# A change to a kernel

A Trainium2 kernel in raw Bass. Each change is traced through the code before it is run; then its result is given, and at the end why.

## The inputs

From the reference program:

~~~python
D_MODEL = 2048
BATCH = 1
SEQ = 256
DEPTH = 1
SSM_WIDTH = D_MODEL // 2
SSM_GROUP = 16
SSM_GROUPS = SSM_WIDTH // SSM_GROUP
SSM_STATE = 64
DT_MIN = 0.001
DT_MAX = 0.1
ATTN_HEADS = 8
HEAD_DIM = 128
ATTN_WIDTH = ATTN_HEADS * HEAD_DIM
MOBA_BLOCK = 256
MOBA_TOPK = 3
Q_BLOCK = 128
REL_BUCKETS = 32
REL_MAX_DIST = 128
D_FF = 4 * D_MODEL
N_MOD = 6
EPS = 1e-6
NEG_INF = -1e30
IN_WIDTH = SSM_WIDTH + 3 * ATTN_WIDTH + 2 * D_MODEL
D_RNN = 2048
N_RNN_BLOCKS = 8
RNN_BLOCK = D_RNN // N_RNN_BLOCKS
CONV_WIDTH = 4
LRU_C = 8.0
N_Q_HEADS = 32
N_KV_HEADS = 4
HEAD_DIM_2 = 64
Q_GROUP = N_Q_HEADS // N_KV_HEADS
WINDOW = 128
ATTN_BLOCK = 128
ROPE_THETA = 10000.0
D_FF_2 = 4 * D_MODEL
RMS_EPS = 1e-6
NEG_INF_2 = -1e30
IN_SPLITS = (D_RNN, D_RNN, N_Q_HEADS * HEAD_DIM_2, N_KV_HEADS * HEAD_DIM_2, N_KV_HEADS * HEAD_DIM_2, D_MODEL, D_MODEL)
IN_OFFSETS = tuple(int(o) for o in np.cumsum(IN_SPLITS)[:-1])
D_IN = int(sum(IN_SPLITS))
_drawn_inputs = setup_inputs
def setup_inputs(seed=0):
    out = dict(first_inputs(seed))
    for name, value in second_inputs(seed + 1).items():
        if name != "x":
            out[name + "_2"] = value
    return out
def setup_inputs(seed=0):
    import zlib
    import numpy as np
    out = dict(_drawn_inputs(seed))
    spreads = {}
    factors = {'rel_bias': 2.681,
     'norm_mix_g': 8.0,
     'ssm_a_re': 64.0,
     'ssm_a_im': 64.0,
     'ssm_log_dt': 64.0,
     'ssm_b_re': 64.0,
     'ssm_b_im': 64.0,
     'ssm_c_re': 64.0,
     'ssm_c_im': 64.0,
     'b_glu': 35.349,
     'norm_mlp_g': 5.078,
     'b_rg_a_2': 61.472,
     'b_rg_x_2': 8.0,
     'attn_sinks_2': 4.004,
     'conv_b_2': 3.519}
    for name, (base, spread) in spreads.items():
        noise = np.random.default_rng([zlib.crc32(name.encode()), seed]).standard_normal(out[name].shape)
        drawn = base * np.exp(spread * noise) if base else spread * noise
        out[name] = __import__('jax').numpy.asarray(drawn.astype(out[name].dtype))
    for name, factor in factors.items():
        out[name] = (out[name] * factor).astype(out[name].dtype)
    return out
~~~

## The kernel

This version passes the check below. Parts that the changes do not touch are left out, as marked.

~~~python
from contextlib import ExitStack
import math
import numpy as np
import concourse.bass as bass
from concourse import mybir
from concourse.alu_op_type import AluOpType as ALU
F32 = mybir.dt.float32
F32R = mybir.dt.float32r
I32 = mybir.dt.int32
ACT = mybir.ActivationFunctionType
AX = mybir.AxisListType.X
P = 128
T = 256
# ... lines 14 to 19 left out
NADA = 64
STAGES = 8
# ... lines 22 to 30 stand in the diff
MAGIC = 12582912.0
TWO_PI = 2.0 * math.pi
# ... lines 33 to 45 left out
def constants():
    ident = np.eye(P, dtype=np.float32)
# ... lines 48 to 56 left out
    part = np.zeros((P, 4), np.float32)
# ... lines 58 to 62 left out
    return {"c_ident": ident, "c_hot": hot, "c_neg": neg, "c_part": part, "c_flip": ident[::-1], "c_mask": mask, "c_same": np.tile(np.eye(32, dtype=np.float32), (4, 4)),
# ... lines 64 to 67 left out
    def one(self):
        self.n += 1
        return self.n
class Points:
    def __init__(self, sem, *names):
        self.sem = sem
        self.value = {name: i + 1 for i, name in enumerate(names)}
    def at(self, name):
        return self.sem, self.value[name]
# ... lines 77 to 89 left out
    def __init__(self, name, i, first, units, nk, operand, ready, freed, by_token=False):
        self.name, self.i, self.first, self.units, self.nk = name, i, first, units, nk
# ... lines 92 to 116 left out
def program(nc, ctx, I, out, scr_x, scr_b):
    def sb(name, shape, dt=F32):
        return ctx.enter_context(nc.sbuf_tensor(name, shape, dt))
    def sem(name):
        return ctx.enter_context(nc.semaphore(name))
# ... lines 122 to 125 left out
    with nc.sbuf_tensor("RF", [P, 16384], F32) as RF:
        pass
    R = sb("R", [P, 16384], F32R)
    F = sb("F", [P, 24576])
    ident = sb("ident", [P, P])
    ones = sb("ones", [P, P])
    cols = sb("cols", [P, 480])
    mod = sb("mod", [P, 96])
    der = sb("der", [P, 16, 16])
    part = sb("part", [P, 4])
# ... lines 136 to 138 left out
    aacc = sb("aacc", [P, 1024])
    PS = ctx.enter_context(nc.psum_tensor("PS", [P, 8, 512], F32))
    def fv(off, n):
        return F[:, off:off + n]
    def f3(off, k, n=T):
        return F[:, off:off + k * n].rearrange("p (k n) -> p k n", k=k)
    w2 = lambda n: I[n].rearrange("o a b -> (o a) b")
    rows = lambda n: I[n].rearrange("o (k p) -> (o k) p", p=P)
# ... lines 147 to 158 stand in the diff
    ct = F[:, CT:CT + 2048].rearrange("p (c f s) -> p c f s", c=2, f=8)
    ffr = F[:, FFR:FFR + 2048].rearrange("p (r n) -> p r n", r=2)
    C_C, C_G1, C_BADA = 0, 16, 32
    C_GM, C_GF, C_SD, C_BG = 128, 144, 160, 168
    C_PRE, C_POST, C_MPRE, C_MPOST, C_LAM = 176, 192, 208, 224, 240
    C_CW, C_CB, C_BA, C_BX = 256, 320, 336, 352
# ... lines 165 to 167 left out
    cact, A1, A2, hbg, spc, hba, hbx, eps = (dcol(i) for i in range(8))
    th_c, lam9, lam10, lamz, lamz2, lamq, eps2, gfp = dcol(8), dcol(9), dcol(10), dcol(11), dcol(12), dcol(13), dcol(14, 1), dcol(15)
# ... lines 170 to 173 left out
    mag, ec, es, fr, fi = (pv(i) for i in range(5))
    dt_, th_, a_, b_, c_, d_, g_ = (pv(i) for i in range(5, 12))
    ec2, es2, ar, ai, mag2, fr2, fi2 = dt_, th_, a_, b_, c_, d_, g_
# ... lines 177 to 181 left out
    ALONE = 6
    sv_of = lambda m: sv_[m % 2 if m < ALONE else m % 4]
# ... lines 184 to 190 stand in the diff
    ct2 = [x.rearrange("p (f s) -> p f s", f=8) for x in ct2_]
    xh_ = [RF[:, 10240:11264], RF[:, 11264:12288], *ct2_]
# ... lines 193 to 202 left out
    ss2, r1 = fv(8960, 256), fv(8704, 256)
# ... lines 204 to 221 left out
    acc_done, row_done, acc_folded = sem("acc_done"), sem("row_done"), sem("acc_folded")
    c_in, small_in, x_in, hot_in, bc_in, bias_in, rope_in = (sem(n) for n in (
        "c_in", "small_in", "x_in", "hot_in", "bc_in", "bias_in", "rope_in"))
    x2_in = [sem(f"x2_in{p}") for p in range(4)]
    x_saved, bias_saved, out_saved = sem("x_saved"), sem("bias_saved"), sem("out_saved")
# ... lines 227 to 235 stand in the diff
    c_masked, b_made, m_turned, m_copied = sem("c_masked"), sem("b_made"), sem("m_turned"), sem("m_copied")
    row_copied, row_turned, modrow, acc_turned, modacc = (sem(n) for n in (
        "row_copied", "row_turned", "modrow", "acc_turned", "modacc"))
    n1_scaled, n1_hi, h_ready = sem("n1_scaled"), sem("n1_hi"), sem("h_ready")
# ... lines 240 to 351 left out
    for x in panels:
        if x.two_sums:
            x.bank = 4 * (x.i % 2)
        elif x.name in ("o", "conv") or x.name == "ff2" and x.i < 12:
            x.bank = 2 * (x.i % 4)
        elif x.name in ("KV", "Q"):
            x.bank = 4
        elif x.name == "ff2":
            x.bank = 2 * (x.i % 2)
        else:
            x.bank = 2 * (order[id(x)] % 2)
    def passed(name, i):
# ... lines 364 to 380 stand in the diff
            if x.units < 8 or x.name in ("glu", "ps", "pa"):
                return n, 7
            if 2 <= x.ids.index(n) < 5 and (x.name != "ff1" or x.i > 1):
# ... lines 384 to 386 left out
    resume, closes = 0, []
# ... lines 388 to 402 left out
    TICKS += range(len(TAKEN), NW)
    def prepared(n):
        if n < 0:
            return [at_ada[n + NADA]] + [at_unit[i] for i in EARLY.get(n + NADA, ())]
        if n < len(TAKEN):
            return []
# ... lines 409 to 421 stand in the diff
            (at_unit[97], at_unit[440], pair(RAWN, V, V + 1024), (y_done, 16)))
    def time_of(j):
        return next((t for t in more if t[0] <= j < t[1]), None)
    place_of, latest = [], [-1] * STAGES
    for j in range(len(units)):
# ... lines 427 to 434 left out
    def words(j):
        i = slot(j)
        return raw[:, i, :] if i < RAWN else time_of(j)[2][i]
    def before(j):
        return users[slot(j)][nth[j] - 1] if nth[j] else None
    def consumed(j):
        kind, n = units[j][0], units[j][1]
# ... lines 442 to 446 left out
    def sync_program():
        for j, (kind, n, nk, src) in enumerate(units):
# ... lines 449 to 452 left out
            sp.dma_start(words(j).rearrange("p (k n) -> p k n", k=nk), src).then_inc(raw_in[slot(j)], 16)
# ... lines 454 to 456 left out
                sp.dma_start(out[0, i * P:(i + 1) * P, q * 512:q * 512 + 512], Xt[:, i, q * 512:q * 512 + 512]).then_inc(out_saved, 16)
        sp.wait_ge(out_saved, 128)
# ... lines 459 to 466 stand in the diff
            if free[b] is not None:
                pe.wait_ge(*free[b])
        def condition():
            pe.wait_ge(c_in, 32)
            pe.transpose(PS[:, 6, 0:16], S0[0:16, :], ident[0:16, 0:16]).then_inc(p_once.sem, 1)
        def columns():
            pe.wait_ge(small_in, 16 * 18)
            pe.wait_ge(*v_once.at("ldt"))
            for i, (S, n) in enumerate(((S0, 128), (S1, 128), (S2, 112), (S3, 96))):
                t = pe.transpose(PS[:, 7, i * 128:i * 128 + n], S[0:n, :], ident[0:n, 0:n])
            t.then_inc(p_once.sem, 1)
        def bias():
# ... lines 479 to 485 stand in the diff
            for f2 in range(8):
                bank = 4 + f2 % 3
                if f2 >= 3:
                    pe.wait_ge(x_copied, f2 - 2)
                for i in range(2):
                    for j in range(2):
                        kt = 2 * f2 + j
# ... lines 493 to 497 left out
        def stats(point, src, made, read, bank=4):
            pe.wait_ge(*made)
            pe.wait_ge(*v_once.at("ones"))
            wait_bank(bank)
            pe.matmul(PS[:, bank, 0:T], ones[:, :], src, start=True, stop=True).then_inc(p_once.sem, 1)
            free[bank] = read
        def stats_by_tile(point, ahead, first, read):
            pe.wait_ge(n_sum, ahead)
            pe.wait_ge(*v_once.at("ones"))
# ... lines 507 to 513 left out
        def x_sums():
            pe.wait_ge(*v_once.at("ones"))
            wait_bank(4)
            for p in range(4):
                pe.wait_ge(sq_done, p + 1)
                for m in range(4):
                    t = pe.matmul(PS[:, 4, 0:T], ones[:, :], fv(9216 + m * T, T), start=(p + m == 0), stop=(p == m == 3))
                t.then_inc(sq_used, 1)
                yield
# ... lines 523 to 556 stand in the diff
                t = pe.matmul(PS[:, bank, j:j + 1], a[:, j * P:j * P + P], ones[:, 0:1], start=True, stop=True)
            t.then_inc(acc_turned, 1)
            free[bank] = (modacc, g + 1)
            yield
# ... lines 561 to 567 stand in the diff
            free[bank] = (modacc, g + 1)
            yield
        def b_turn():
            pe.wait_ge(bc_in, 32)
            wait_bank(5)
            wait_bank(6)
            by_p = bnat.rearrange("r (m q) -> r m q", q=16)
            for q in range(16):
# ... lines 576 to 597 stand in the diff
                pe.wait_ge(c_masked, ci + 1)
                for half in range(2):
                    wait_bank(5 + half)
                    for j in range(4):
                        t = pe.transpose(PS[:, 5 + half, j * P:j * P + P], ct[:, ci, 4 * half + j, :], ident[:, :])
                    t.then_inc(m_turned, 1)
# ... lines 604 to 608 left out
            pe.wait_ge(m_copied, 12)
# ... lines 610 to 616 left out
            t.then_inc(m_turned, 1)
# ... lines 618 to 631 left out
        def ssm():
            pe.wait_ge(m_copied, 8)
# ... lines 634 to 687 left out
        def head(hd):
# ... lines 689 to 706 left out
            pe.matmul(PS[:, ba, 128:256], vn[:, 1, vh], pt[:, 256:384], start=False, stop=True,
                      skip_group_check=True).then_inc(av_done, 1)
# ... lines 709 to 727 left out
        def pair(pr):
# ... lines 729 to 734 left out
            hs = [slice(64 * x, 64 * x + 64) for x in range(2)]
# ... lines 736 to 756 left out
            for x in range(2):
                t = pe.matmul(PS[hs[x], ba[0], 128:256], fv(VN + 256 + kv * 64, 64), pt[:, 384 * x + 256:384 * x + 384], start=False, stop=True,
                              skip_group_check=True)
# ... lines 760 to 864 left out
        def side(n):
# ... lines 866 to 870 left out
            if n == -NADA + 25:
                bias()
            if n == X_SUMS:
# ... lines 874 to 890 stand in the diff
                new.append(bias_tiles())
            new += [head(hd) for hd in range(8) if n == HEAD_TICK[hd]]
            new += [turn_merged(*m) for m in merges(n)]
            if n == end_of["w_out", 3]:
                stats_by_tile("stat2", SQ_RES1 + 3, 0, a_once.at("std2"))
# ... lines 896 to 924 left out
    def vector_program():
        v = vec
        def setup():
            for k in range(4):
# ... lines 929 to 934 stand in the diff
            v.wait_ge(*a_once.at("th"))
            v.scalar_tensor_tensor(cact, th_c, 1.0, PS[:, 6, 0:16], ALU.add, ALU.mult).then_inc(v_own, 1)
            v.wait_ge(v_own, vt.one())
            v.tensor_scalar(cact, cact, 0.5, None, ALU.mult).then_inc(v_once.sem, 1)
# ... lines 939 to 942 left out
        def angles():
            v.wait_ge(*a_once.at("dt"))
# ... lines 945 to 947 left out
            v.wait_ge(*a_once.at("sin"))
            one_less_two_squares(ec).then_inc(v_once.sem, 1)
# ... lines 950 to 955 stand in the diff
            v.tensor_scalar(k, x, 1.0 / TWO_PI, MAGIC, ALU.mult, ALU.add).then_inc(v_own, 1)
            v.wait_ge(v_own, vt.one())
# ... lines 958 to 967 left out
        def inverse(std):
            v.wait_ge(*a_once.at(std))
            v.reciprocal(rstd[:, :], rstd[:, :]).then_inc(v_once.sem, 1)
        def parameters():
# ... lines 972 to 976 left out
            v.wait_ge(*a_once.at("mag"))
            v.tensor_tensor(a_, mag, ec, ALU.mult).then_inc(v_own, 1)
# ... lines 979 to 981 left out
            v.tensor_tensor(b_, mag, es, ALU.mult).then_inc(v_own, 1)
# ... lines 983 to 1020 left out
            v.tensor_tensor(fi2, fi, ar, ALU.mult).then_inc(v_own, 1)
            v.wait_ge(v_own, vt.one())
            v.tensor_tensor(fi2, mag2, fi2, ALU.add).then_inc(v_own, 1)
            v.wait_ge(v_own, vt.one())
            v.tensor_tensor(mag2, mag, mag, ALU.mult).then_inc(v_once.sem, 1)
# ... lines 1026 to 1029 left out
        def softplus():
            lam = col(C_LAM)
            v.tensor_scalar(lam9, lam, -1.0, None, ALU.mult).then_inc(v_own, 1)
            v.wait_ge(v_own, vt.one())
            v.tensor_tensor(lam10, lam9, lam, ALU.min).then_inc(v_once.sem, 1)
            for i in range(3):
                yield
            v.wait_ge(*a_once.at("lam"))
# ... lines 1038 to 1053 left out
            v.tensor_scalar(lam9, lam9, 0.0, None, ALU.max).then_inc(v_own, 1)
            v.wait_ge(v_own, vt.one())
# ... lines 1056 to 1088 stand in the diff
                for s in range(2):
                    t = v.tensor_scalar(spread[:, ci, :, s, :], csr[:, ci, :].rearrange("p (f n) -> p f n", f=8),
                                        part[:, 1 + s:2 + s], 1.0 if ci == 0 else -1.0, ALU.mult, ALU.mult)
# ... lines 1092 to 1095 left out
            bc = lambda x: x.unsqueeze(2).broadcast_to([P, 32, 32])
# ... lines 1097 to 1100 left out
            v.wait_ge(m_copied, 12)
            v.wait_ge(m_turned, 13)
            v.tensor_tensor(t0, c1, bc(ai), ALU.mult)
            v.tensor_tensor(n0, c0, bc(ar), ALU.mult).then_inc(v_own, 1)
            made = vt.one()
            yield
            v.wait_ge(v_own, made)
            v.tensor_tensor(n0, n0, t0, ALU.add)
            yield
            v.tensor_tensor(t1, c0, bc(ai), ALU.mult)
            v.tensor_tensor(n1, c1, bc(ar), ALU.mult).then_inc(v_own, 1)
            made = vt.one()
            yield
            v.wait_ge(v_own, made)
            v.tensor_tensor(n1, n1, t1, ALU.subtract).then_inc(v_once.sem, 1)
# ... lines 1116 to 1122 stand in the diff
            v.wait_ge(v_own, vt.one())
            v.wait_ge(*v_once.at("rstd1"))
            v.wait_ge(*a_once.at("b"))
            for n in range(10):
                if n > 1:
                    k = 8 * q + n - 2
                    v.wait_ge(n1_hi, k + 1)
                    v.scalar_tensor_tensor(h.lo(k), tile(k), mod[:, k:k + 1], h.hi(k).bitcast(F32),
                                           ALU.add, ALU.subtract).then_inc(h_ready, 1)
                if n < 8:
                    k = 8 * q + n
                    if n > 2:
                        v.wait_ge(h_ready, k - 2)
                    v.scalar_tensor_tensor(tile(k), X3[:, k, :], A1[:, k:k + 1], rstd1, ALU.mult, ALU.mult).then_inc(n1_scaled, 1)
                if n == 9:
                    yield
# ... lines 1139 to 1153 stand in the diff
            v.wait_ge(y_done, 16)
# ... lines 1155 to 1161 stand in the diff
            yield
            yield
            v.wait_ge(acc_turned, g + 1)
            for q in range(4):
                rows_, sums = slice(32 * q, 32 * q + 32), PS[32 * q:32 * q + 32, bank, 0:32].rearrange("p (k b) -> p b k", b=4)
                t = v.tensor_tensor(mod[rows_, o:o + 8], sums[:, q, :], cols[rows_, C_BADA + o:C_BADA + o + 8], ALU.add)
            t.then_inc(modacc, 1)
        def ssm():
            for i in range(16):
# ... lines 1171 to 1188 left out
                v.tensor_tensor(bu[:, :, 1, :], bu[:, :, 1, :], z[:, :, 1, :], ALU.subtract).then_inc(v_own, 1)
# ... lines 1190 to 1219 left out
        def head(hd):
# ... lines 1221 to 1245 left out
            v.tensor_tensor(ya.lo(hd), PS[:, ba, 0:256], ya.hi(hd).bitcast(F32), ALU.subtract).then_inc(ya_ready, 1)
        def glu(p, x):
# ... lines 1248 to 1252 left out
            for half in range(2):
# ... lines 1254 to 1257 left out
                if half or p:
                    v.wait_ge(glu_v, 2 * p + half)
# ... lines 1260 to 1265 left out
            v.scalar_tensor_tensor(ys.lo(4 * p, 4), full, 0.5, ys.hi(4 * p, 4).bitcast(F32), ALU.mult, ALU.subtract).then_inc(ys_ready, 1)
            yield
        def banks(x):
            return PS[:, x.bank:x.bank + 2, :].rearrange("p a n -> p (a n)")
        def both_halves(x):
# ... lines 1271 to 1278 stand in the diff
                if i == 0:
                    v.wait_ge(h_ready, 16)
                    v.wait_ge(x_saved, 16)
                v.wait_ge(*a_once.at("part%d" % (2 + i)))
# ... lines 1283 to 1291 left out
        def gate2(x, off, off1, done, made, op, n0):
# ... lines 1293 to 1295 left out
            v.wait_ge(made, 4)
# ... lines 1297 to 1302 left out
            v.scalar_tensor_tensor(op.lo(4 * x.i, 4), turned_bank(x.i), 0.5, op.hi(4 * x.i, 4).bitcast(F32), ALU.mult, ALU.subtract).then_inc(mg_ready, 1)
# ... lines 1304 to 1383 left out
        def rope_tables():
            two = lambda a: a.rearrange("p (j n) -> p j n", j=2)
# ... lines 1386 to 1540 left out
        def rope(x):
# ... lines 1542 to 1563 left out
        def pair(pr):
# ... lines 1565 to 1587 left out
            two = lambda a: a.rearrange("p (a b) -> p a b", a=2)
# ... lines 1589 to 1679 left out
        def finale():
# ... lines 1681 to 1685 left out
            v.wait_ge(*a_once.at("stdf"))
# ... lines 1687 to 1691 left out
            for q in range(4):
                v.wait_ge(*((f_scaled, q + 1) if q < 3 else (o3_scaled, 1)))
                for i in range(2):
                    c = slice(q * 512, q * 512 + 512)
                    og = Ot[:, i, c] if q < 3 else og3[:, i, :]
# ... lines 1697 to 1716 stand in the diff
                v.scalar_tensor_tensor(a, r, cact[:, kt:kt + 1], a, ALU.mult, ALU.add).then_inc(acc_done, 1)
        def main(n):
            if n == -NADA:
                setup()
            for j in prepared(n):
                kind, i = units[j][0], units[j][1]
                if kind == "acc":
                    partial_sum(i, j)
                elif kind == "w":
                    v.wait_ge(hi_done, i + 1)
                    v.tensor_tensor(wlo[:, i % SPN, :], words(j), whi[:, i % SPN, :].bitcast(F32), ALU.subtract).then_inc(lo_done, 1)
        def side(n):
# ... lines 1729 to 1731 left out
            if n == -NADA + 10:
                angles()
            if n == -NADA + 13:
                new.append(parameters())
# ... lines 1736 to 1750 stand in the diff
                new.append(ssm())
            new += [gelu(ft) for ft in range(8) if n == phase_tick(13 + 8 * ft)]
# ... lines 1753 to 1808 left out
    def scalar_program():
        a = act
        def setup():
            a.dma_start(ident[:, :], I["c_ident"]).then_inc(c_in, 16)
# ... lines 1813 to 1818 stand in the diff
            a.activation(th_c, PS[:, 6, 0:16], ACT.Tanh, scale=0.5).then_inc(a_once.sem, 1)
        def columns():
            a.wait_ge(*p_once.at("cols"))
            for i, n in enumerate((128, 128, 112, 96)):
                t = a.copy(cols[:, i * 128:i * 128 + n], PS[:, 7, i * 128:i * 128 + n])
            t.then_inc(a_once.sem, 1)
            a.wait_ge(*a_once.at("cols"))
            a.activation(dt_, col(C_LD, 32), ACT.Exp).then_inc(a_once.sem, 1)
            a.wait_ge(*v_once.at("mag_arg"))
            a.activation(mag, a_, ACT.Exp).then_inc(a_once.sem, 1)
            a.wait_ge(*v_once.at("angle"))
            a.activation(es, th_, ACT.Sin)
            a.activation(ec, th_, ACT.Sin, scale=0.5).then_inc(a_once.sem, 1)
        def x_copies():
            for f2 in range(8):
                a.wait_ge(x_turned, f2 + 1)
# ... lines 1835 to 1842 stand in the diff
                    a.wait_ge(sq_used, p)
                a.activation(fv(9216, 1024), fv(XT + p * 1024, 1024), ACT.Square).then_inc(sq_done, 1)
                yield
                yield
        def b_copy():
# ... lines 1848 to 1854 stand in the diff
                yield
                yield
        def bias_save():
            a.wait_ge(*v_once.at("bias"))
            a.dma_start(scr_b, negr[0:8, :]).then_inc(bias_saved, 16)
        def x_save():
            a.wait_ge(x_copied, 8)
            a.dma_start(scr_x, fv(XT, 4096)).then_inc(x_saved, 16)
        def deviation(point):
            made = {"std1": (sq_used, 4), "std2": p_once.at("stat2"), "std4": p_once.at("stat4")}[point]
            a.wait_ge(*made)
            a.activation(rstd[:, :], PS[:, 4, 0:T], ACT.Sqrt, scale=1.0 / D, bias=eps[:, 0:1]).then_inc(a_once.sem, 1)
        def lambda_exp():
            yield
            a.wait_ge(*v_once.at("lam"))
# ... lines 1870 to 1893 stand in the diff
                for half in range(2):
                    n += 1
                    a.wait_ge(m_turned, n)
                    a.copy(ct[:, ci, 4 * half:4 * half + 4, :], PS[:, 5 + half, :].rearrange("p (a n) -> p a n", a=4)).then_inc(m_copied, 1)
# ... lines 1898 to 1900 left out
            a.wait_ge(m_turned, 13)
            a.copy(fv(SW, 256), PS[:, 6, 0:256]).then_inc(m_copied, 1)
        def norm1(q):
            for n in range(8):
                k = 8 * q + n
                a.wait_ge(n1_scaled, k + 1)
                a.activation(h.hi(k), norm_tile(k), ACT.Identity, bias=mod[:, k:k + 1]).then_inc(n1_hi, 1)
# ... lines 1908 to 1910 left out
        def copied(x, dst, done):
            a.wait_ge(*passed(x.name, x.i))
            a.copy(dst, banks(x)).then_inc(done, 1)
# ... lines 1914 to 2049 left out
        def convolve(x):
# ... lines 2051 to 2062 left out
            for m in range(4):
                k = 4 * p + m
                t = a.activation(xc3[:, k, :], full[:, m * T:m * T + T], ACT.Identity, scale=cols[:, C_CW + 48 + k:C_CW + 49 + k],
                                 bias=cols[:, C_CB + k:C_CB + k + 1])
# ... lines 2067 to 2186 left out
        def turned_x():
            for j in range(8):
                i, q = j % 2, j // 2
                a.wait_ge(f_turned, j + 1)
                a.copy(Xt[:, i, q * 512:q * 512 + 512], PS[:, 4 + j % 4, :]).then_inc(f_copied, 1)
# ... lines 2192 to 2198 left out
        def finale():
            a.wait_ge(*v_once.at("ms"))
            a.activation(rsf, rsf, ACT.Sqrt, scale=1.0 / D, bias=eps[:, 0:1]).then_inc(a_once.sem, 1)
        def main(n):
            if n == -NADA:
                setup()
            for j in prepared(n):
                if units[j][0] == "w":
# ... lines 2207 to 2210 left out
                    a.activation(whi[:, i % SPN, :], words(j), ACT.Copy).then_inc(hi_done, 1)
        def side(n):
# ... lines 2213 to 2223 left out
            if n == NEARLY + 1:
                x_save()
            if n == SOFTPLUS_TICK:
# ... lines 2227 to 2235 stand in the diff
            if n in NORM1:
                new.append(norm1(NORM1.index(n)))
# ... lines 2238 to 2511 left out
~~~

## The check

Each version is built for the chip and then run in the instruction-level simulator with its race detector on. The run must end, and the outputs must be finite and agree with the reference within bounds. A version can fail by a data race, a semaphore race, a deadlock, NaN or inf, wrong values, a read of memory that it has not written, or a refusal by the build. The simulator fills memory that was never written with NaN and refuses most reads of bytes that still belong to an earlier tile.

## Change 1, to the kernel above

~~~diff
--- before.py
+++ after.py
@@ -22,9 +22,10 @@
 ADAP = ((20, 0), (78, 16), (84, 21), (101, 29), (185, 96), (207, 96), (300, 128))
 LAG = 2
 HALF = 128
-NEARLY = 19
-TAKEN = {37 + n * 26 // 15: n for n in range(16)}
-EARLY = {a - 3: (n,) for a, n in TAKEN.items()} | {61 + n: (16 + n,) for n in range(3)}
+NTAKEN = 17
+NEARLY = NTAKEN + 3
+TAKEN = {33: 0} | {36 + n * 27 // (NTAKEN - 1): n + 1 for n in range(NTAKEN - 1)}
+EARLY = {31: (0,)} | {a - 3: (n,) for a, n in TAKEN.items() if n} | {61 + n: (NTAKEN + n,) for n in range(3)}
 NWIDE = 56
 NXN = 16
 SSM0 = 24
@@ -147,12 +148,13 @@
     XT, GA, GB, U, E0, STG, BB, SW, XN, LB, CT = 0, 0, 4096, 8192, 10240, 12288, 14336, 14336, 17408, 17408, 19456
     Q, K, V, BH, AW, GLT, XR, FFR = 10240, 12288, 14336, 16384, 18432, 20880, 10240, 0
     XC, Q2, KK, VN, ROT, GW, AWK2, GT, O = 0, 4096, 14336, 15360, 16384, 17408, 20480, 14336, 4096
+    X2 = 21504
     S0, S1, S2, S3 = (fv(STG + 128 * i, 128) for i in range(4))
     ldt = fv(STG + 512, 2)
     relb, hot, negr = fv(STG + 516, 8), fv(STG + 524, 384), fv(STG + 908, 384)
     xn = f3(XN, 2, D)
     csr = f3(BB + 1024, 2, 512)
-    bnat, bsr = fv(XN, 2048), F[:, BB:BB + 1024].rearrange("p (q c t) -> p q c t", q=16, c=2)
+    bnat, bsr = fv(X2, 2048), F[:, BB:BB + 1024].rearrange("p (q c t) -> p q c t", q=16, c=2)
     X3, u3, xr3, xc3, O3 = f3(XT, 16), f3(U, 8), f3(XR, 16), f3(XC, 16), f3(O, 16)
     q3, k3, bh, vn = f3(Q, 8), f3(K, 8), f3(BH, 8), f3(U, 2, 1024)
     lb = F[:, LB:LB + 2048].rearrange("p (c f s) -> p c f s", c=2, f=8)
@@ -184,7 +186,6 @@
     ptmp2 = quad(SW + 2560)
     ptmp16 = fv(16384, 1024).rearrange("p (k n) -> p k n", k=16)
     u_even, u_odd = (u3.rearrange("p f (c e) -> p f e c", e=2)[:, :, e, :] for e in range(2))
-    X2 = 21504
     turned32, folded, same = fv(X2, 1024), fv(X2 + 1024, 32), fv(X2 + 1056, P)
     lb2 = fv(X2, 2048).rearrange("p (c f s) -> p c f s", c=2, f=8)
     ct2_ = [fv(X2 + 2048, 1024), RF[:, 15360:16384]]
@@ -227,9 +228,9 @@
     v_own, a_own, g_own = sem("v_own"), sem("a_own"), sem("g_own")
     vt, at, gt_ = Tally(), Tally(), Tally()
     v_once = Points(sem("v_once"), "ones", "eps", "eps2", "cact", "ldt", "mag_arg", "angle", "turn", "turn2", "f", "f2",
-                    "bias", "gfp", "rstd1", "ct2", "ga0", "ga1", "ga2", "A2", "rstd2", "angle2", "rope", "lam", "spc", "ss2", "rstd3", "r1", "y", "rstd4",
+                    "bias", "row0", "gfp", "rstd1", "ct2", "ga0", "ga1", "ga2", "A2", "rstd2", "angle2", "rope", "lam", "spc", "ss2", "rstd3", "r1", "y", "rstd4",
                     "rs4", "ms", "msr", "rstdf")
-    a_once = Points(sem("a_once"), "th", "cols", "dt", "mag", "sin", "std1", "b", "part0", "part1", "part2", "part3", "part4", "std2", "sin2", "lam", "std3", "std3b",
+    a_once = Points(sem("a_once"), "th", "cols", "dt", "mag", "sin", "b", "std1", "part0", "part1", "part2", "part3", "part4", "std2", "sin2", "lam", "std3", "std3b",
                     "std4", "stdf")
     p_once = Points(sem("p_once"), "c", "cols", "b", "bias", "stat2", "stat3", "stat3b", "stat4", "stat4b")
     x_turned, x_copied, sq_done, sq_used = sem("x_turned"), sem("x_copied"), sem("sq_done"), sem("sq_used")
@@ -364,17 +365,16 @@
         return unit_done, end_of[name, i] + 1
     wada = w2("w_ada")
     units = []
-    acc_groups = [(1, 0), (1, 1), (2, 0), (2, 1), (3, 0), (3, 1), (4, 0), (4, 1), (5, 0), (5, 1)]
+    acc_groups = [(2, 0), (2, 1), (3, 0), (3, 1), (4, 0), (4, 1), (5, 0), (5, 1)]
     def ada_src(g, q, kt):
         return wada[kt * P:(kt + 1) * P, g * D + q * 1024:g * D + q * 1024 + 1024].rearrange("p (k n) -> p k n", k=1)
     def weight_unit(n):
         return "w", n, 4 if panel_of[n].nk == 4 else 2, unit_src[n]
     for a in range(NADA):
-        kt, q = a % 32 // 2, a // 32
-        units.append(("acc", 16 * q + kt, 1, ada_src(1, q, kt)) if a % 2 == 0 else ("row", 16 * q + kt, 1, ada_src(0, q, kt)))
+        units.append(("row", a, 1, ada_src(a % 2, a // 32, a % 32 // 2)))
         units += [weight_unit(n) for n in EARLY.get(a, ())]
     NSTART = len(units)
-    extra = [("acc", 32 + 16 * n + kt, 1, ada_src(g, q, kt)) for n, (g, q) in enumerate(acc_groups[2:]) for kt in range(16)]
+    extra = [("acc", 16 * n + kt, 1, ada_src(g, q, kt)) for n, (g, q) in enumerate(acc_groups) for kt in range(16)]
     def close_at(n):
         while True:
             x = panel_of[n]
@@ -409,13 +409,15 @@
         first = max(NSTART, at_unit[min(n - 1 + LOOK, NW - 1)] + 1)
         return range(first, at_unit[min(n + LOOK, NW - 1)] + 1)
     acc_tick = {units[j][1]: n for n in TICKS for j in prepared(n) if units[j][0] == "acc"}
-    close_tick = [-32, len(TAKEN)] + [n for n, bank in closes]
-    assert all(acc_tick[16 * g + 15] < close_tick[g] for g in range(2, 10))
-    close_bank = [4, 4] + [bank for n, bank in closes]
+    close_tick = [n for n, bank in closes]
+    assert all(acc_tick[16 * g + 15] < close_tick[g] for g in range(8))
+    close_bank = [bank for n, bank in closes]
     row_bank, row_close_bank = (0, 7), (2, 5)
     rstd1 = PS[:, 4, T:2 * T]
     def norm_tile(k):
-        return PS[:, ((2, 3, 5) if k < 8 else (5, 6, 7))[k % 8 % 3], 0:T]
+        if k < 8:
+            return PS[:, 2 + k % 4 // 2, k % 2 * T:k % 2 * T + T]
+        return PS[:, (5, 6, 7)[k % 8 % 3], 0:T]
     pair = lambda i, a, b: {i: fv(a, 1024), i + 1: fv(b, 1024)}
     tables, outputs = pair(RAWN, E0, E0 + 1024), pair(RAWN + 2, CT, CT + 1024)
     more = ((0, NXN, tables, None), (NXN, NWIDE, {**tables, **outputs}, (x_copied, 8)), (NWIDE, NSTART, outputs, (x_copied, 8)),
@@ -459,8 +461,10 @@
         sp.wait_ge(x_saved, 16)
         sp.wait_ge(bias_saved, 16)
     X_TURN, COLUMNS, X_SUMS = -NADA + 6, -NADA + 10, -NADA + 12
-    B_TURN, MATRICES, MATRICES_C = -NADA + 24, -NADA + 40, len(TAKEN) + 4
-    ROW_CLOSE, NORM1 = [-32, len(TAKEN)], [-31, len(TAKEN) + 1]
+    B_TURN, MATRICES_C = -NADA + 11, len(TAKEN) + 2
+    MATRIX = (-NADA + 17, -NADA + 18, -NADA + 19, -NADA + 37)
+    MATRIX_TURN = (-NADA + 23, -NADA + 26, -NADA + 30, -NADA + 40)
+    ROW_CLOSE, NORM1 = [-33, len(TAKEN)], [-32, len(TAKEN) + 1]
     def tensor_program():
         free = {b: (h_ready, 8) if b in (2, 3) else None for b in range(8)}
         def wait_bank(b):
@@ -479,7 +483,7 @@
             pe.wait_ge(hot_in, 64)
             pe.wait_ge(*a_once.at("cols"))
             pe.matmul(PS[0:8, 7, 0:384], relb[0:32, :], hot[0:32, :], start=True, stop=True).then_inc(p_once.sem, 1)
-            free[7] = v_once.at("bias")
+            free[7] = v_once.at("row0")
         def x_turn():
             pe.wait_ge(x_in, 32)
             pe.wait_ge(*v_once.at("cact"))
@@ -523,34 +527,34 @@
                 yield
             free[4] = a_once.at("std1")
         def row_matmuls(n, j):
-            q, kt = n // 16, n % 16
+            q, g, kt = n // 32, n % 2, n % 32 // 2
             pe.wait_ge(*landed(j))
             if n == 0:
                 pe.wait_ge(*v_once.at("cact"))
-            if q and kt == 0:
+            if n == 32:
                 wait_bank(row_bank[1])
             for part in range(4):
                 o = 32 * part
-                t = pe.matmul(PS[o:o + 1, row_bank[q], 0:T], cact[:, kt:kt + 1], words(j)[:, part * T:part * T + T],
-                              start=(kt == 0), stop=(kt == 15))
+                t = pe.matmul(PS[o:o + 1, row_bank[q], g * T:g * T + T], cact[:, kt:kt + 1], words(j)[:, part * T:part * T + T],
+                              start=(n % 32 == 0), stop=(kt == 15), skip_group_check=True)
             t.then_inc(row_done, 1)
         def row_close(q):
             bank = row_close_bank[q]
             pe.wait_ge(row_copied, q + 1)
             if q:
                 wait_bank(bank)
-                wait_bank(bank + 1)
-            for j in range(8):
-                half, c = j % 2, j // 2
-                o = 32 * half
-                t = pe.matmul(PS[:, bank + half, c:c + 1], aacc[o:o + 1, c * P:c * P + P], ones[o:o + 1, 0:1], start=True, stop=True)
+            for g in range(2):
+                for c in range(2):
+                    o = 512 * q + T * g + P * c
+                    t = pe.matmul(PS[:, bank, 8 * g + 4 * c:8 * g + 4 * c + 4], aacc[:, o:o + P], ident[:, 0:P:32],
+                                  start=(g + c == 0), stop=True, skip_group_check=True)
             t.then_inc(row_turned, 1)
             if q:
                 for bank in (4, 5, 6, 7):
                     free[bank] = (h_ready, 16)
             yield
         def acc_close(g, bank):
-            a = fv(U + 1024 * g, 1024) if g < 2 else aacc[:, :]
+            a = aacc[:, :]
             pe.wait_ge(acc_done, 16 * g + 16)
             wait_bank(bank)
             for j in range(8):
@@ -561,7 +565,7 @@
         def acc_fold(g, bank):
             yield
             yield
-            pe.wait_ge(acc_folded, g - 2)
+            pe.wait_ge(acc_folded, g)
             pe.wait_ge(bias_in, 16 * 10)
             wait_bank(bank)
             pe.matmul(PS[:, bank, 0:32], same, folded, start=True, stop=True).then_inc(acc_turned, 1)
@@ -576,22 +580,15 @@
                 t = pe.transpose(PS[:, 5 + q // 8, q % 8 * 64:q % 8 * 64 + 64], by_p[0:64, :, q], ident[0:64, 0:64])
             t.then_inc(p_once.sem, 1)
             free[5] = free[6] = a_once.at("b")
-        def matrices():
-            for i in range(4):
-                yield
-            n = 0
-            for k in (2, 3, 0, 1):
-                xh = xh_[k].rearrange("p (f s) -> p f s", f=8)
-                pe.wait_ge(b_made, n // 2 + 1)
-                for half in range(2):
-                    wait_bank(5 + half)
-                    for j in range(4):
-                        t = pe.transpose(PS[:, 5 + half, j * P:j * P + P], xh[:, 4 * half + j, :], ident[:, :])
-                    t.then_inc(m_turned, 1)
-                    n += 1
-                    free[5 + half] = (m_copied, n)
-                    yield
-                yield
+        def matrix(m):
+            xh = xh_[(2, 3, 0, 1)[m]].rearrange("p (f s) -> p f s", f=8)
+            pe.wait_ge(b_made, m + 1)
+            for half in range(2):
+                wait_bank(5 + half)
+                for j in range(4):
+                    t = pe.transpose(PS[:, 5 + half, j * P:j * P + P], xh[:, 4 * half + j, :], ident[:, :])
+                t.then_inc(m_turned, 1)
+                free[5 + half] = (m_copied, 2 * m + half + 1)
         def matrices_c():
             n = 8
             for ci in range(2):
@@ -874,17 +871,15 @@
                 new.append(x_sums())
             if n == B_TURN:
                 b_turn()
-            if n == NORM1[0]:
-                free[5] = h_ready, 8
-            if n == MATRICES:
-                new.append(matrices())
-            if n == MATRICES_C + 1:
+            if n in MATRIX_TURN:
+                matrix(MATRIX_TURN.index(n))
+            if n == MATRICES_C + 2:
                 new.append(matrices_c())
             if n == SSM0:
                 new.append(ssm())
             for g, t in enumerate(close_tick):
                 if n == t:
-                    new.append((acc_close if g < 3 else acc_fold)(g, close_bank[g]))
+                    new.append((acc_fold if g else acc_close)(g, close_bank[g]))
             if n in ROW_CLOSE:
                 new.append(row_close(ROW_CLOSE.index(n)))
             if n == end_of["k", 0] + 2:
@@ -929,6 +924,7 @@
                 t = v.memset(xh_[k], 0.0)
             t.then_inc(v_own, 1)
             vt.one()
+            v.memset(PS[:, row_bank[0], :], 0.0)
             v.memset(ones[:, :], 1.0).then_inc(v_once.sem, 1)
             v.memset(eps, 1e-6).then_inc(v_once.sem, 1)
             v.memset(eps2, 1e-12).then_inc(v_once.sem, 1)
@@ -950,6 +946,8 @@
         def bias():
             v.wait_ge(*p_once.at("bias"))
             v.tensor_tensor(negr[0:8, :], PS[0:8, 7, 0:384], negr[0:8, :], ALU.add).then_inc(v_once.sem, 1)
+            v.wait_ge(*v_once.at("bias"))
+            v.memset(PS[:, row_bank[1], :], 0.0).then_inc(v_once.sem, 1)
             v.tensor_tensor(gfp, gfc, col(C_PRE), ALU.mult).then_inc(v_once.sem, 1)
         def reduce_angle(x, k):
             v.wait_ge(v_own, vt.one())
@@ -1056,33 +1054,30 @@
             v.scalar_tensor_tensor(lam9, lamq, 2.0, lam9, ALU.mult, ALU.add).then_inc(v_own, 1)
             v.wait_ge(v_own, vt.one())
             v.tensor_scalar(spc, lam9, -4.0, None, ALU.mult).then_inc(v_once.sem, 1)
-        def matrices():
+        def matrix(n):
+            k = (2, 3, 0, 1)[n]
             m_ = fv(18432, 1024).rearrange("p (c t q) -> p c t q", c=2, t=32)
             bc = lambda x: x.unsqueeze(2).broadcast_to([P, 32, 16])
             bre, bim = (bsr[:, :, i, :].rearrange("p q t -> p t q") for i in range(2))
-            v.wait_ge(*a_once.at("b"))
-            v.wait_ge(x_copied, 8)
-            v.wait_ge(*v_once.at("f2"))
-            for n, k in enumerate((2, 3, 0, 1)):
-                a, b, op = ((bre, bim, ALU.subtract), (bim, bre, ALU.add))[k % 2]
-                if n:
-                    v.wait_ge(b_made, n)
-                cr, cm = (fr, fi) if k < 2 else (fr2, fi2)
-                xh = xh_[k].rearrange("p (t s q) -> p t s q", t=32, s=2)
-                v.tensor_tensor(m_[:, 0], a, bc(cr), ALU.mult)
-                yield
-                v.tensor_tensor(m_[:, 1], b, bc(cm), ALU.mult).then_inc(v_own, 1)
-                made = vt.one()
-                yield
-                v.wait_ge(v_own, made)
-                for s in range(2):
-                    hs = slice(64 * s, 64 * s + 64)
-                    t = v.tensor_tensor(xh[hs, :, s, :], m_[hs, 0], m_[hs, 1], op)
-                t.then_inc(b_made, 1)
-                yield
+            a, b, op = ((bre, bim, ALU.subtract), (bim, bre, ALU.add))[k % 2]
+            if n == 0:
+                v.wait_ge(*a_once.at("b"))
+                v.wait_ge(x_copied, 8)
+                v.wait_ge(*v_once.at("f2"))
+            else:
+                v.wait_ge(b_made, n)
+            cr, cm = (fr, fi) if k < 2 else (fr2, fi2)
+            xh = xh_[k].rearrange("p (t s q) -> p t s q", t=32, s=2)
+            v.tensor_tensor(m_[:, 0], a, bc(cr), ALU.mult)
+            v.tensor_tensor(m_[:, 1], b, bc(cm), ALU.mult).then_inc(v_own, 1)
+            v.wait_ge(v_own, vt.one())
+            for s in range(2):
+                hs = slice(64 * s, 64 * s + 64)
+                t = v.tensor_tensor(xh[hs, :, s, :], m_[hs, 0], m_[hs, 1], op)
+            t.then_inc(b_made, 1)
         def matrices_c():
             spread = F[:, CT:CT + 2048].rearrange("p (c f s n) -> p c f s n", c=2, f=8, s=2)
-            v.wait_ge(row_done, 32)
+            v.wait_ge(row_done, 64)
             v.wait_ge(bc_in, 64)
             v.wait_ge(hot_in, 64)
             for ci in range(2):
@@ -1116,7 +1111,6 @@
         def norm1(q):
             s8 = slice(8 * q, 8 * q + 8)
             tile = norm_tile
-            v.wait_ge(modacc, q + 1)
             v.wait_ge(modrow, q + 1)
             v.scalar_tensor_tensor(A1[:, s8], mod[:, 16 + 8 * q:24 + 8 * q], 1.0, cols[:, C_G1 + 8 * q:C_G1 + 8 * q + 8],
                                    ALU.add, ALU.mult).then_inc(v_own, 1)
@@ -1139,15 +1133,20 @@
         def factor1():
             v.wait_ge(*a_once.at("std1"))
             v.reciprocal(rstd1, rstd[:, :]).then_inc(v_once.sem, 1)
-        def modulation(kind, g):
-            o = 8 * g if kind == "row" else acc_groups[g][0] * 16 + acc_groups[g][1] * 8
-            two = lambda a: a.rearrange("p (h c) -> p h c", h=2)
-            b = row_close_bank[g] if kind == "row" else close_bank[g]
-            sums = PS[:, b:b + 2, 0:4] if kind == "row" else two(PS[:, b, 0:8])
-            yield
-            v.wait_ge(*((row_turned, g + 1) if kind == "row" else (acc_turned, g + 1)))
-            v.tensor_tensor(two(mod[:, o:o + 8]), sums, two(cols[:, C_BADA + o:C_BADA + o + 8]),
-                            ALU.add).then_inc(modrow if kind == "row" else modacc, 1)
+        def rows_added(q):
+            yield
+            v.wait_ge(row_turned, q + 1)
+            for g in range(2):
+                o = 16 * g + 8 * q
+                by_part = lambda a: a.rearrange("p (r c) -> p r c", r=4)
+                sums = PS[:, row_close_bank[q], 8 * g:8 * g + 8].rearrange("p (c r) -> p r c", c=2)
+                t = v.tensor_tensor(by_part(mod[:, o:o + 8]), sums, by_part(cols[:, C_BADA + o:C_BADA + o + 8]), ALU.add)
+            t.then_inc(modrow, 1)
+        def modulation(g):
+            o = acc_groups[g][0] * 16 + acc_groups[g][1] * 8
+            yield
+            v.wait_ge(acc_turned, g + 1)
+            v.tensor_tensor(mod[:, o:o + 8], PS[:, close_bank[g], 0:8], cols[:, C_BADA + o:C_BADA + o + 8], ALU.add).then_inc(modacc, 1)
         def folding(g):
             o = acc_groups[g][0] * 16 + acc_groups[g][1] * 8
             bank = close_bank[g]
@@ -1155,7 +1154,7 @@
             v.wait_ge(acc_done, 16 * g + 16)
             v.transpose(turned32, aacc[:, :]).then_inc(v_own, 1)
             v.wait_ge(v_own, vt.one())
-            if g > 3:
+            if g > 1:
                 v.wait_ge(acc_turned, g)
             v.tensor_reduce(folded, turned32.rearrange("p (b c) -> p b c", c=32), AX, ALU.add).then_inc(acc_folded, 1)
             yield
@@ -1271,8 +1270,6 @@
             i = x.i
             v.wait_ge(*passed(x.name, i))
             if x.name == "u":
-                if i == 0:
-                    v.wait_ge(acc_turned, 2)
                 v.wait_ge(*a_once.at("part%d" % i))
                 v.tensor_tensor(fv(U + 1024 * i, 1024), banks(x), half_sum(i), ALU.add).then_inc(evac_v["u"], 1)
             else:
@@ -1697,20 +1694,16 @@
                     v.scalar_tensor_tensor(Xt[:, i, c], og, rsf[:, i:i + 1], Xt[:, i, c], ALU.mult, ALU.add).then_inc(f_out, 1)
         def partial_sum(idx, j):
             g, kt = idx // 16, idx % 16
-            a = fv(U + 1024 * g, 1024) if g < 2 else aacc[:, :]
+            a = aacc[:, :]
             r = words(j)
             v.wait_ge(*landed(j))
             if kt == 0:
                 if g == 0:
-                    v.wait_ge(*v_once.at("cact"))
+                    v.wait_ge(row_turned, 2)
                 elif g == 1:
-                    v.wait_ge(sq_used, 4)
-                elif g == 2:
-                    v.wait_ge(row_turned, 2)
-                elif g == 3:
-                    v.wait_ge(acc_turned, 3)
+                    v.wait_ge(acc_turned, 1)
                 else:
-                    v.wait_ge(acc_folded, g - 3)
+                    v.wait_ge(acc_folded, g - 1)
                 v.tensor_scalar(a, r, cact[:, 0:1], None, ALU.mult).then_inc(acc_done, 1)
             else:
                 v.wait_ge(acc_done, idx)
@@ -1736,15 +1729,15 @@
             if n == -NADA + 28:
                 bias()
                 factor1()
-            if n == MATRICES:
-                new.append(matrices())
+            if n in MATRIX:
+                matrix(MATRIX.index(n))
             if n == MATRICES_C:
                 new.append(matrices_c())
             for g, t in enumerate(close_tick):
                 if n == t:
-                    new.append(modulation("acc", g) if g < 3 else folding(g))
+                    new.append(folding(g) if g else modulation(g))
             if n in ROW_CLOSE:
-                new.append(modulation("row", ROW_CLOSE.index(n)))
+                new.append(rows_added(ROW_CLOSE.index(n)))
             if n in NORM1:
                 new.append(norm1(NORM1.index(n)))
             if n == SSM0:
@@ -1813,6 +1806,8 @@
             a.dma_start(S0[0:16, :], rows("c")).then_inc(c_in, 16)
             for i in range(2):
                 a.dma_start(xn[:, i, :], I["x"][0, i * P:(i + 1) * P, :]).then_inc(x_in, 16)
+            for i, name in enumerate(("ssm_b_re", "ssm_b_im")):
+                a.dma_start(bnat[32 * i:32 * i + 32, :], I[name].rearrange("o (t s) n p -> (o t) (s n p)", s=2)).then_inc(bc_in, 16)
             a.wait_ge(*v_once.at("eps"))
             a.activation(der[:, 14, 1:2], eps[:, 0:1], ACT.Tanh)
             a.wait_ge(*p_once.at("c"))
@@ -1835,8 +1830,6 @@
                 a.copy(fv(XT + f2 * 512, 512), PS[:, 4 + f2 % 3, :]).then_inc(x_copied, 1)
                 if f2 % 2:
                     yield
-            for i, name in enumerate(("ssm_b_re", "ssm_b_im")):
-                a.dma_start(bnat[32 * i:32 * i + 32, :], I[name].rearrange("o (t s) n p -> (o t) (s n p)", s=2)).then_inc(bc_in, 16)
             a.wait_ge(x_copied, 8)
             for p in range(4):
                 if p:
@@ -1848,7 +1841,6 @@
             a.wait_ge(*p_once.at("b"))
             a.copy(fv(BB, 1024), PS[:, 5:7, :].rearrange("p a n -> p (a n)")).then_inc(a_once.sem, 1)
         def c_loads():
-            a.wait_ge(m_turned, 8)
             for i, name in enumerate(("ssm_c_re", "ssm_c_im")):
                 a.dma_start(csr[:, i, :].rearrange("q (f n) -> q f n", f=8),
                             I[name].rearrange("o (f g) p n -> (o g p) f n", g=8)).then_inc(bc_in, 16)
@@ -1870,24 +1862,13 @@
             a.activation(lam10, lam10, ACT.Exp).then_inc(a_once.sem, 1)
             warm_sqrt()
         def row_copy(q):
-            a.wait_ge(row_done, 16 * q + 16)
-            if q:
-                a.wait_ge(row_turned, q)
-            for part in range(4):
-                o = part // 2 * 32
-                t = a.copy(aacc[o:o + 1, part % 2 * T:part % 2 * T + T], PS[32 * part:32 * part + 1, row_bank[q], 0:T])
-            t.then_inc(row_copied, 1)
-        def matrices():
-            for i in range(4):
-                yield
-            n = 0
-            for m, ci in ((lb2, 0), (lb2, 1), (lb, 0), (lb, 1)):
-                for half in range(2):
-                    n += 1
-                    a.wait_ge(m_turned, n)
-                    a.copy(m[:, ci, 4 * half:4 * half + 4, :], PS[:, 5 + half, :].rearrange("p (a n) -> p a n", a=4)).then_inc(m_copied, 1)
-                    yield
-                yield
+            a.wait_ge(row_done, 32 * q + 32)
+            a.copy(aacc[:, 512 * q:512 * q + 512], PS[:, row_bank[q], :]).then_inc(row_copied, 1)
+        def matrix(n):
+            m, ci = ((lb2, 0), (lb2, 1), (lb, 0), (lb, 1))[n]
+            for half in range(2):
+                a.wait_ge(m_turned, 2 * n + half + 1)
+                a.copy(m[:, ci, 4 * half:4 * half + 4, :], PS[:, 5 + half, :].rearrange("p (a n) -> p a n", a=4)).then_inc(m_copied, 1)
         def matrices_c():
             n = 8
             for ci in range(2):
@@ -2227,9 +2208,9 @@
                 new.append(lambda_exp())
             if n == X_SUMS + 8:
                 deviation("std1")
-            if n == MATRICES:
-                new.append(matrices())
-            if n == MATRICES_C + 1:
+            if n in MATRIX_TURN:
+                matrix(MATRIX_TURN.index(n))
+            if n == MATRICES_C + 2:
                 new.append(matrices_c())
             if n in (-33, -1):
                 row_copy(0 if n == -33 else 1)
~~~

### Trace

1. The hunks, in order.
- Constants: `NTAKEN = 17`, `NEARLY = 20`, new `TAKEN` and `EARLY`.
- `X2 = 21504` is defined earlier, and `bnat` moves from `XN` to `fv(X2, 2048)`, words 21504..23551 of `F`.
- `v_once` gains `row0`. `a_once` swaps `b` ahead of `std1`.
- `acc_groups` loses (1,0) and (1,1). All 64 ada units become `row` units, and the close lists shrink.
- `norm_tile` for k < 8 uses halves of banks 2 and 3.
- Ticks: `B_TURN` = -53, `MATRIX` = (-47, -46, -45, -27), `MATRIX_TURN` = (-41, -38, -34, -24), `MATRICES_C` = 19, `ROW_CLOSE` = [-33, 17], `NORM1` = [-32, 18].
- Tensor: `free[7]` becomes `row0`. `row_matmuls`, `row_close`, `acc_close`, `acc_fold` and `matrix` change, and `free[5] = h_ready, 8` goes.
- Vector: memsets of banks 0 and 7, `matrix`, `row_done` 64, `rows_added`, and renumbered waits.
- Scalar: the `bnat` loads move into `setup`, `c_loads` loses `a.wait_ge(m_turned, 8)`, and `row_copy` copies a whole bank.

2. `TAKEN` has keys 33, then 36 + n*27//16 = 36, 37, 39, ..., 61. The step exceeds 1, so there are 17 distinct keys. `EARLY` has 31, then 33, 34, 36, ..., 58, then 61, 62, 63 for units 17..19. No key repeats, and 20 units match `NEARLY`.

3. Do the two groups in one bank survive? n=0 is (q0, g0, kt0) with `start` true. It writes `PS[o:o+1, 0, 0:256]` for o = 0, 32, 64, 96, one quadrant each. n=1 is g1, columns 256..511, with `start` false. The Trainium skill, PSUM — Partial Sum Buffer, states that a starting matmul clears the written-bits of the whole bank on its quadrants, and that a later non-starting matmul overwrites where bits are clear. So n=1 overwrites, and n=2..31 add. n=32 restarts on bank 7. The columns are disjoint, as that idiom demands.

4. Are the whole-bank copies fed with written bytes? `v.memset(PS[:, row_bank[0], :], 0.0)` precedes `cact` on Vector, and n=0 waits `v_once.at("cact")`. The memset of bank 7 follows `v.wait_ge(*v_once.at("bias"))` and raises `row0`. n=32 waits it through `wait_bank(row_bank[1])` with `free[7] = v_once.at("row0")`. Scalar's earlier read of bank 7 is behind `pe.wait_ge(*a_once.at("cols"))` in `bias`. `row_copy` waits `row_done` 32 and 64, one increment per unit. Its targets are `aacc` columns 0..511 and 512..1023, which are disjoint, so the dropped `row_turned` wait guarded nothing that remains. Both memsets are fp32 writes by Vector, legal on PSUM.

5. `row_close` values. out[m, r] = `aacc[32r, o+m]` through `ident[:, 0:P:32]`. Column 8g+4c+r holds feature 1024q + 256r + 128c + m, which is tile 8q+2r+c. `rows_added` reads "(c r) -> r c" against `mod` as "(r c)", index 2r+c, at o = 16g+8q. This matches the shift `mod[:, k]` and the scale `mod[:, 16 + 8 * q:...]`. The other partitions are zero from the memset, so no NaN enters the product. `modrow` is raised after both g, which covers the removed `modacc` wait in `norm1`.

6. `norm_tile`, k<8: k=0,1 in bank 2, k=2,3 in bank 3, k=4,5 in bank 2, k=6,7 in bank 3. Does Vector touch a bank while Scalar reads it? The order is write 0, write 1, then wait `n1_hi` 1, read 0, write 2. Write 1 goes to `PS[:, 2, 256:512]` with no wait on `n1_hi`. Scalar's activation of tile 0 reads `PS[:, 2, 0:256]` after `n1_scaled` 1. Nothing orders these two. Likewise Vector's read of tile 0 can overlap Scalar's read of tile 1, and write 3 can overlap Scalar's read of tile 2 in bank 3. The same PSUM page states that two engines on one bank and quadrant collide even at disjoint columns, reads included. Before the change, neighbouring tiles sat in banks 2, 3, 5. This is an unordered same-bank pair on every trip.

7. Byte reuse in the same loop: write 4 reuses tile 0's bytes after `v.wait_ge(h_ready, k - 2)` = 2, which covers the read of tile 0, itself behind `n1_hi` 1. Write 7 waits 5 and reuses tile 3. At byte level the loop is ordered, so step 6 is a conflict by bank only.

8. `bnat` at X2. The loads now start in `setup`. `turned32`, `folded`, `same` and `lb2` alias it. `b_turn` reads after `bc_in` 32. The first write to `lb2` is Scalar's `matrix(0)` at -41, behind `m_turned` 1, which Tensor raises after `b_turn`. `ct2_[0]` begins at 23552, just past the end. The load of `same` is left out.

9. `a_once` order. `b_turn` is at -53 and `deviation("std1")` at `X_SUMS + 8` = -44. The tick of Scalar's `b_copy` is left out, so its place before `std1` cannot be confirmed. On Vector, `bias` raises `bias`, `row0`, `gfp` in the listed order.

10. Banks 5 and 6. `b_turn` calls `wait_bank(5)` and `wait_bank(6)`, and whether `x_turn` sets these to `x_copied` is left out. In `matrix(m)` `free` becomes `m_copied` 2m+half+1: 1, 2 up to 7, 8, matching Scalar's increments. `row_close(1)` at 17 waits bank 5 at `m_copied` 7. `norm1(1)` writes banks 6 and 7 behind `modrow` 2. That follows `row_copied` 2, which Scalar issues at -1, after `matrix(3)`.

11. Deadlock at -47? Vector's `matrix(0)` waits `b`, `x_copied` 8 and `f2`. `parameters` starts at -51 as a generator on Vector itself, and must raise `f2` within four ticks. Its yields are left out. `m_` at 18432..19455 overlaps `xn`, and `x_copied` 8 orders it after the `x_turn` reads.

12. `c_loads` without `m_turned` 8. It writes `csr`, words 15360..16383, while `bsr` is 14336..15359, so they do not overlap. It also raises `bc_in` from 32 to 64, while `b_turn` waits `bc_in` 32. If `c_loads` is issued after `b_copy`, then `a.wait_ge(*p_once.at("b"))` orders it. Its tick is left out. If it came earlier, increments of the C loads could meet the wait for 32.

13. Renumbered waits. `acc_turned`: g=0 gives 1, and `acc_fold(g)` gives g+1. `acc_folded` reaches g at `folding(g)`, as `acc_fold` waits. `partial_sum` g=2 waits `acc_folded` 1, g=7 waits 6. g=0 waits `row_turned` 2 before it overwrites `aacc`. `folding` g=2 waits `acc_turned` 2, the previous read of `folded`. All counts agree. The removed `acc_turned` 2 wait guarded `U` accumulators that no longer exist.

14. Weighing. Values, written bytes and counts close in steps 3, 4, 5 and 13. Steps 9 to 12 rest on left-out lines and show no fault in print. The one unordered pair the printed lines show is step 6: Vector writing tile 1 into bank 2 while Scalar reads tile 0 there, at tick -32. It is permitted on every schedule, although the bytes are disjoint and ordered. The forecast is a data race by PSUM bank conflict.

Verdict before the run: it fails with a data race (chance of passing: 40 in 100).

### Result

The version failed with a data race.

~~~text
PsumBankConflict: PSUM bank conflict (core 0): Activation READ(PS) and the earlier DVE WRITE(PS) both use PSUM bank 2, partitions 0-31, and nothing orders them: the earlier instruction is DVE instruction #72 and engine Activation is only synchronized with DVE instructions through #71.
Prior Instruction I-22607 : DVE TensorScalarPtr out=[dt.float32@PS_set+1280:[[4096, 128], [1, 256]]] in=[dt.float32@F_set+256:[[24576, 128], [1, 256]], dt.float32@der_set+17:[[256, 128], [1, 1]], dt.float32@PS_set+2304:[[4096, 128], [1, 256]]] op0=AluOpType.mult reverse0=False op1=AluOpType.mult reverse1=False apply_transpose=False is_tensor_scalar_addr=False is_scalar_tensor_tensor=True is_tensor_tensor_scan=False negate_second_output=False  update:S[n1_scaled]++1
Current Instruction I-27206 : ACT Activation wait:S[n1_scaled]>=1 out=[dt.float32r@R_set:[[16384, 128], [1, 256]]] in=[dt.float32@PS_set+1024:[[4096, 128], [1, 256]], dt.float32@mod_set:[[96, 128], [1, 1]], 1, 0] func=ActivationFunctionType.Identity  update:S[n1_hi]++1
~~~

## Trying a fix

Step 6 found this. The write at `PS_set+1280` is Vector's tile 1, bank 2 columns 256 to 511; Scalar's read at `PS_set+1024` is tile 0, and `n1_scaled` 1 orders only DVE #71. Neighbouring tiles need different banks, so the repair is in `norm_tile`.

~~~diff
--- before.py
+++ after.py
@@ -417,5 +417,5 @@
     def norm_tile(k):
         if k < 8:
-            return PS[:, 2 + k % 4 // 2, k % 2 * T:k % 2 * T + T]
+            return PS[:, 2 + k % 2, k % 4 // 2 * T:k % 4 // 2 * T + T]
         return PS[:, (5, 6, 7)[k % 8 % 3], 0:T]
     pair = lambda i, a, b: {i: fv(a, 1024), i + 1: fv(b, 1024)}
~~~

While Scalar may read tile n-1, Vector reads tile n-2 and writes tile n, both in the other bank; the next `n1_hi` wait ends that read. A half is reused after four tiles, which `h_ready` k-2 covers. No count or space changes, and Tensor still waits `h_ready` 8 for banks 2 and 3. The risk is a second fault in steps 9 to 12, hidden by this one and resting on left-out ticks. Chance of passing: 84 in 100.

The patched version passed the check.

The run bears out that separating neighbouring tiles by bank is enough; the patched version was not run on a chip. The patch cures the fault and keeps both banks, the halves and the overlap of neighbouring tiles. The other branch already rotates three banks. "Tensor still waits `h_ready` 8 for banks 2 and 3" is too wide: `row_close(0)` writes bank 2 without it, ordered by `modrow` 1 instead.

## Why change 1 failed

The deciding rule is in the Trainium skill, PSUM — Partial Sum Buffer: two engines must not use one bank and quadrant at once, even at disjoint columns. Before the change, the rotation over banks 2, 3 and 5 kept neighbouring tiles apart. A chip would be harmed where the accesses overlap: that page reports an error status and wrong reads, while a write that collides only with a read landed intact.

The trace in hindsight. Step 6 decided it. Its further pairs hold as well: Vector's read of tile 0 against Scalar's read of tile 1, and the pair in bank 3; the repair removes them too. Step 14 speaks of one unordered pair where step 6 lists three. Steps 8 to 12 rested on left-out lines. The patched version keeps that code, so the simulator accepts the `a_once` order, the `f2` wait and `c_loads` without `m_turned` 8. The stated chance of passing, 40, was too high for a pair unordered on every schedule.

To carry over. When a change packs pipelined tiles into halves of one PSUM bank, check for each pair of tiles in use together whether one engine can write or read one half while another engine writes or reads the other half in the same quadrant. Waits that order the bytes need not order the bank and quadrant.
